# A change to a kernel

A Trainium2 kernel in raw Bass. Each change is traced through the code before it is run; then its result is given, and at the end why.

## The inputs

From the reference program:

~~~python
D_MODEL = 2048
BATCH = 1
SEQ = 256
DEPTH = 2
HEAD_DIM = 128
MIX_WIDTH = 2048
Q_BLOCK = 128
ROPE_THETA = 10000.0
EPS = 1e-6
MASKED = -1e30
FORCED = 1e9
NSA_HEADS = 8
NSA_KV_GROUPS = 2
NSA_CMP_LEN = 32
NSA_CMP_STRIDE = 16
NSA_CMP_HIDDEN = 256
NSA_SEL_LEN = 64
NSA_SEL_TOPN = 16
NSA_WINDOW = 512
DIFF_HEADS = 4
DIFF_QK_DIM = 64
DIFF_V_DIM = 128
DSA_HEADS = 12
DSA_KV_HEADS = 4
IDX_HEADS = 16
IDX_DIM = 64
DSA_TOPK_MAX = 256
MEM_HEADS = 4
MEM_LEN = 256
EVEN_SPLITS = (
    NSA_HEADS * HEAD_DIM,
    6 * NSA_KV_GROUPS * HEAD_DIM,
    NSA_HEADS * 3,
    NSA_HEADS * HEAD_DIM,
    DIFF_HEADS * 2 * DIFF_QK_DIM,
    DIFF_HEADS * 2 * DIFF_QK_DIM,
    DIFF_HEADS * DIFF_V_DIM,
    DIFF_HEADS * DIFF_V_DIM,
    MEM_HEADS * HEAD_DIM,
    MEM_HEADS * HEAD_DIM,
)
EVEN_IN = sum(EVEN_SPLITS)
ODD_IN = sum(ODD_SPLITS)
DEPTH_2 = 1
POOL_WIDTH = 1024
POOL_WINDOWS = (2, 4, 8, 16)
POOL_GROUPS = len(POOL_WINDOWS)
POOL_GROUP = POOL_WIDTH // POOL_GROUPS
def setup_inputs(seed=0):
    out = dict(first_inputs(seed))
    for name, value in second_inputs(seed + 1).items():
        if name != "x":
            out[name + "_2"] = value
    return out
def setup_inputs(seed=0):
    import zlib
    import numpy as np
    out = dict(_drawn_inputs(seed))
    spreads = {}
    factors = {'norm_gain': 3.049,
     'mem_norm_gain': 8.0,
     'mem_qk_gain': 8.0,
     'nsa_qk_gain': 8.0,
     'diff_qk_gain': 5.539,
     'diff_lambda': 7.103,
     'diff_subln_gain': 6.381,
     'dsa_qk_gain': 8.0,
     'g_mix_2': 4.806,
     'g_cross_2': 8.0,
     'g_mem_2': 8.0,
     'g_ffn_2': 64.0,
     'g_final_2': 7.839}
    for name, (base, spread) in spreads.items():
        noise = np.random.default_rng([zlib.crc32(name.encode()), seed]).standard_normal(out[name].shape)
        drawn = base * np.exp(spread * noise) if base else spread * noise
        out[name] = __import__('jax').numpy.asarray(drawn.astype(out[name].dtype))
    for name, factor in factors.items():
        out[name] = (out[name] * factor).astype(out[name].dtype)
    return out
~~~

## The kernel

This version passes the check below. Parts that the changes do not touch are left out, as marked.

~~~python
import math
from contextlib import ExitStack
import concourse.bass as bass
from concourse import mybir
import numpy as np
F32 = mybir.dt.float32
F32R = mybir.dt.float32r
BF16 = mybir.dt.bfloat16
I32 = mybir.dt.int32
U32 = mybir.dt.uint32
ALU = mybir.AluOpType
ACT = mybir.ActivationFunctionType
AX = mybir.AxisListType.X
P = 128
D = 2048
S = 256
NT = S // P
KC = D // P
DH = 128
# ... lines 20 to 22 left out
RAW = 4
COLS = 512
STEP_GZ, STEP_CI = 352, 368
N_CMP, CMP_STRIDE, CMP_LEN, CMP_HID = 15, 16, 32, 256
E1 = 128
# ... lines 28 to 70 left out
        self.src, self.shape = src, shape
# ... lines 72 to 75 left out
def build_in(nc, A, out, ctx):
    def sb(name, shape, dt=F32):
        return ctx.enter_context(nc.sbuf_tensor(name, shape, dt))
    def sem(name):
        return ctx.enter_context(nc.semaphore(name))
    ps = ctx.enter_context(nc.psum_tensor("ps", [P, 8, 512], F32))
# ... lines 82 to 85 left out
    raw = sb("raw", [P, RAW, 2048])
    w_hi = sb("w_hi", [P, 2, 2048], F32R)
    w_lo = sb("w_lo", [P, 2, 2048], F32R)
    c_hi = sb("c_hi", [P, 2, S], F32R)
    c_lo = sb("c_lo", [P, 2, S], F32R)
# ... lines 91 to 98 left out
    def W(off, *shape):
        n = int(np.prod(shape))
        assert off + n <= WORK, (off, shape)
        v = work[:, off:off + n]
        if len(shape) == 2:
            v = v.rearrange("p (a b) -> p a b", a=shape[0])
        elif len(shape) == 3:
            v = v.rearrange("p (a b c) -> p a b c", a=shape[0], b=shape[1])
        return v
    landed = [sem(f"landed{s}") for s in range(RAW)]
    hi_done = sem("hi_done")
    lo_done = sem("lo_done")
    item_used = sem("item_used")
# ... lines 112 to 118 left out
    both = sem("both")
# ... lines 120 to 140 left out
    rel_used = sem("rel_used")
    const_in = sem("const_in")
    mem_in = sem("mem_in")
    mem_half = sem("mem_half")
    late_in = sem("late_in")
    bank_done = sem("bank_done")
# ... lines 147 to 153 stand in the diff
    x_in = sem("x_in")
    fin_in = sem("fin_in")
    fin_sum = sem("fin_sum")
    fin_var = sem("fin_var")
    fin_sd = sem("fin_sd")
    dve_out = sem("dve_out")
# ... lines 160 to 162 left out
    gelu_done = sem("gelu_done")
# ... lines 164 to 173 left out
    hv_ready = sem("hv_ready")
# ... lines 175 to 177 left out
    flushed = sem("flushed")
    gate_ready = sem("gate_ready")
    gate_used = sem("gate_used")
    c_hi_done = sem("c_hi_done")
    c_lo_done = sem("c_lo_done")
# ... lines 183 to 188 left out
        def __init__(self, w, c0, c1, dst, step=COLS, order=(0, 1, 2, 3)):
# ... lines 190 to 280 left out
    QTR = 32
    PARTS = E1 // QTR
    order = [("U", 0), ("U", 1)]
    for q in range(PARTS):
        order.append(("V", q))
        if q + 2 < PARTS:
# ... lines 287 to 294 stand in the diff
            self.first, self.blocks, self.split = len(turn_counts) - 1, blocks, split
            for b, (_, outs) in enumerate(blocks):
                a, d = turn_counts[-1]
                n = len(outs)
                if split:
                    turn_counts.append((a + n, d + n))
                elif (self.first + b) % 2 == 0 and not dve_only:
# ... lines 302 to 311 left out
    def row_turn(src, gain, quarters=(0, 1, 2, 3), shift=0):
# ... lines 313 to 317 left out
        return Turn(blocks, split=True)
    units = []
    class Attention:
        def __init__(self, us, aside=False, spare=False):
# ... lines 322 to 324 left out
            self.rework = us[0]["kind"] in ("diff", "dilated")
            self.depth = 2 if self.rework or not aside else 1
            for n, u in enumerate(us, self.first):
                u["bank"], u["banks"] = (4 + n % 2, 2) if aside or spare else ((4, 5, 2, 3)[n % 4], 4)
# ... lines 329 to 381 left out
    ROPE_C = W(23952, 256)
# ... lines 383 to 424 left out
    plan["ad"] = Attention(plain_units(
        8, lambda h: DQT[:, h], lambda h: DKT[:, h],
        lambda h: (lambda c_: D_PROJ[:, c_, 3072 + h * DH:3072 + (h + 1) * DH]),
        lambda t, h: Y[:, t, h * DH:(h + 2) * DH], mask=mask2, causal_keys=True, kind="dilated"), aside=True)
# ... lines 429 to 440 left out
    TG = 8
    STEPS = S // TG
    CTS = [W(QTR * S * q, QTR, S) for q in range(2)]
    E1T = W(19936, S)
    E2T = W(20192, S)
    GT = W(20448, S)
# ... lines 447 to 458 stand in the diff
    V16 = W(12288, NT, 16, 16)
    I16F = W(12800, NT, 16, 16)
    CAND = W(13312, 8, 256)
    SC16 = W(15360, NT, 8, 16)
    CI16F = W(15616, NT, 8, 16)
# ... lines 464 to 471 left out
    plan["keys"] = Turn([([KEYS[:, t, 0] for t in range(NT)] + [KEYS[:, t, 1] for t in range(NT)],
                          [(W(19936, 2 * S), (0, P), (0, 2 * S), None)]),
                         ([KEYS[:, t, 2] for t in range(NT)], [(GT, (0, P), (0, S), None)])])
    mk_kept = nc.dram_tensor("mk_kept", (P, 4, S), F32, kind="Internal").ap()
    mv_kept = nc.dram_tensor("mv_kept", (P, NT, 512), F32, kind="Internal").ap()
# ... lines 477 to 484 left out
    def _(sp):
        for c, landing in ((0, mem_half), (D // 2, mem_in)):
            for t in range(NT):
                sp.dma_start(Y[:, t, c:c + D // 2], A["mem"][t * P:(t + 1) * P, c:c + D // 2]).then_inc(landing, 16)
        for n in range(n_static):
            it = items[n]
            if n == 0:
                sp.wait_ge(mem_half, 32)
            if n == 2:
                sp.wait_ge(mem_in, 32)
            if n >= RAW:
                sp.wait_ge(lo_done, n - RAW + 1)
            dst = raw[:, n % RAW, 0:it.size]
            sp.dma_start(dst, it.src).then_inc(landed[n % RAW], 16)
            if n == RAW - 1:
                for t in range(NT):
                    sp.dma_start(x[:, t], A["x"][0, t * P:(t + 1) * P]).then_inc(x_in, 16)
        uu = A["w_u_t"]
# ... lines 503 to 517 stand in the diff
                    sp.dma_start(raw[:, s], src[bass.ds(4 * i + (q * QTR + s), 1)].rearrange("a p c -> p (a c)")
                                 ).then_inc(landed[s], 16)
        for t in range(NT):
            sp.wait_ge(dve_out, t + 1)
            sp.dma_start(out[0, t * P:(t + 1) * P, 1024:2048], x[:, t, 1024:2048]).then_inc(out_done, 16)
# ... lines 523 to 533 left out
    class Steps:
        def __init__(self, eng, s):
            self.eng, self.s, self.n, self.phase = eng, s, 0, 0
            self.sq = 0
            self.pairs = 0
            self.hands = 0
        def done(self, ins):
            self.n += 1
            ins.then_inc(self.s, 1)
            self.eng.wait_ge(self.s, self.n)
        def meet(self):
            self.arrive()
            self.wait_all()
        def arrive(self):
            self.phase += 1
            self.eng.drain().then_inc(over, 1)
# ... lines 550 to 560 left out
        def pair_at(self, slot):
            self.pairs += 1
            self.eng.drain().then_inc(both, 1)
            yield from self.until(slot)
            self.eng.wait_ge(both, 2 * self.pairs)
        def pair(self):
            self.pairs += 1
            self.eng.drain().then_inc(both, 1)
            self.eng.wait_ge(both, 2 * self.pairs)
        def hand(self):
            self.eng.drain().then_inc(handed, 1)
# ... lines 572 to 583 left out
    def _(pe):
        st = Steps(pe, None)
# ... lines 586 to 608 left out
        def gemm(g, side=None, turned=None, turning=None):
            n_full = sum(w == g.step for w in g.widths)
            def group(i, q, width, turned=None, turning=None, order=(0, 1, 2, 3)):
                par = (g.first + q) % 2
                for j in range(4):
                    if turned:
                        pe.wait_ge(turn_dve, turn_counts[plan[turned].first + 2 * j + 2][1])
                    pe.wait_ge(lo_done, 4 * i + (4 * g.first + j + 1))
                    n = 4 * g.first + j
                    for k in range(4):
                        c = 4 * order[j] + k
                        for t in range(NT):
                            o = ps[:, 2 * par + t, 0:width]
                            hi, lo = hT_hi[:, c, t * P:(t + 1) * P], hT_lo[:, c, t * P:(t + 1) * P]
                            wh = w_hi[:, j % 2, k * width:(k + 1) * width]
                            wl = w_lo[:, j % 2, k * width:(k + 1) * width]
# ... lines 625 to 627 left out
                    mm.then_inc(item_used, 1)
# ... lines 629 to 639 left out
            pairs = n_full // 2 if n_full >= 4 and side is None and not turned and not turning else 0
# ... lines 641 to 655 left out
        def out_part(g, p, rows=None, ahead=0, turning=None, side=None):
# ... lines 657 to 660 left out
            for m, (j, c, begins, ends) in enumerate(steps):
# ... lines 662 to 670 left out
                for k in range(4):
                    for t in range(NT):
                        o = ps[:, 2 * ((g.first + n_sum) % 2) + t, :]
                        hi, lo = hT_hi[:, 4 * j + k, t * P:(t + 1) * P], hT_lo[:, 4 * j + k, t * P:(t + 1) * P]
                        wh, wl = w_hi[:, n % 2, k * COLS:(k + 1) * COLS], w_lo[:, n % 2, k * COLS:(k + 1) * COLS]
# ... lines 676 to 703 left out
        def scores(n):
# ... lines 705 to 708 left out
            for i in range(2):
                o = ps[:, u["bank"], i * w:(i + 1) * w]
                if u["mask"] is not None:
                    pe.matmul(o, identb[:], u["mask"][:, u["tile"], 0:w], start=(i == 0), stop=False,
                              skip_group_check=True)
                    mm = pe.matmul(o, u["q"][i], u["k"][i][:, 0:w], start=False, stop=True, skip_group_check=True)
                else:
                    mm = pe.matmul(o, u["q"][i], u["k"][i][:, 0:w], start=(i == 0), stop=True,
                                   skip_group_check=True)
# ... lines 718 to 788 left out
        def cmp_gemm(side):
            for j in range(2):
                pe.wait_ge(evac_act, cmp_act0 - 1 + j)
                pe.wait_ge(evac_dve, cmp_dve0 - 1 + j)
                for q in range(4):
# ... lines 794 to 796 left out
                    for l in range(8):
# ... lines 798 to 801 left out
                        first, last = q + l == 0, q == 3 and l == 7
# ... lines 803 to 807 left out
        def first_side():
# ... lines 809 to 813 left out
            yield from turn_steps(plan["raw"])
# ... lines 815 to 826 left out
            for j in range(2):
                for g in range(2):
                    for c in range(2):
                        mm = pe.matmul(ps[0:N_CMP, 7, (2 * j + g) * P:(2 * j + g + 1) * P],
                                       CHT[:, j, c, g * 16:g * 16 + N_CMP], W2[:, j, c], start=(c == 0), stop=(c == 1),
                                       skip_group_check=True)
# ... lines 833 to 959 left out
        out_part(g_out2, 1, rows="y2", ahead=2, turning=("mem2", (3, 5, 6)))
# ... lines 961 to 973 left out
        for j in range(4):
            n = 4 * co_first + j
            pe.wait_ge(lo_done, n + 1)
            for t in range(NT):
# ... lines 978 to 980 left out
                for k in range(4):
                    hi, lo = hT_hi[:, k, t * P:(t + 1) * P], hT_lo[:, k, t * P:(t + 1) * P]
                    wh, wl = w_hi[:, n % 2, k * 512:(k + 1) * 512], w_lo[:, n % 2, k * 512:(k + 1) * 512]
# ... lines 984 to 986 left out
            mm.then_inc(item_used, 1)
# ... lines 988 to 1008 left out
        for g in range(4):
# ... lines 1010 to 1012 left out
            for j in range(4):
                n = 4 * (pq_first + g) + j
                pe.wait_ge(lo_done, n + 1)
                if g == 0:
                    pe.wait_ge(turn_dve, turn_counts[plan["x4"].first + 2 * j + 2][1])
                for k in range(4):
                    for c in range(4):
# ... lines 1020 to 1022 left out
                        last = j == 3 and k == 3
                        kc = 4 * j + k
                        pe.matmul(o, w_hi[:, n % 2, a:a + P], hT_hi[:, kc], start=first, stop=False,
                                  skip_group_check=True)
                        pe.matmul(o, w_hi[:, n % 2, a:a + P], hT_lo[:, kc], start=False, stop=False,
                                  skip_group_check=True)
                        mm = pe.matmul(o, w_lo[:, n % 2, a:a + P], hT_hi[:, kc], start=False, stop=last,
                                       skip_group_check=True)
                mm.then_inc(item_used, 1)
# ... lines 1032 to 1039 left out
        def activations(i, s, q):
            pe.wait_ge(lo_done, 4 * i + (u_first[q] + s + 1))
            if q > 0:
                pe.wait_ge(sums_done, 4 * i + ((q - 1) * QTR + s + 1))
                for k0 in range(0, KC, 2):
                    for k in (k0, k0 + 1):
                        pe.matmul(ps[:, s % 2, :], w_hi[:, s % 2, k * P:(k + 1) * P],
                                  hT[:, k].rearrange("p n t -> p (n t)"), start=(k == 0), stop=False,
                                  skip_group_check=True)
                    for k in (k0, k0 + 1):
                        mm = pe.matmul(ps[:, s % 2, 0:S], w_lo[:, s % 2, k * P:(k + 1) * P], hT_hi[:, k], start=False,
                                       stop=(k == KC - 1), skip_group_check=True)
                mm.then_inc(item_used, 1)
                return
            pe.wait_ge(gelu_done, 4 * i + (s + 1))
            o = ps[:, s % 2, 0:S]
            for k in range(KC):
                wh, wl = w_hi[:, s % 2, k * P:(k + 1) * P], w_lo[:, s % 2, k * P:(k + 1) * P]
                pe.matmul(o, wh, hT_hi[:, k], start=(k == 0), stop=False)
# ... lines 1059 to 1079 stand in the diff
                ch, cl = c_hi[:, s % 2, t * P:(t + 1) * P], c_lo[:, s % 2, t * P:(t + 1) * P]
# ... lines 1081 to 1111 stand in the diff
                activations(i, s, 0)
        st.take()
        turn(plan["keys"])
        pe.drain().then_inc(gate_ready, 2)
# ... lines 1116 to 1132 stand in the diff
                for s in range(RAW):
# ... lines 1134 to 1145 stand in the diff
    ANG_R, ANG_CS = W(18528, NT, 2, 16), W(19648 + 32, NT, 2, 16)
    def sm(a, n=1):
        return small[:, a:a + n]
    def hv(ap, h):
        return ap.rearrange("p (h d) -> p h d", h=h)
    def head_jobs(t, c0, n, dh, g, scale=1.0, rope=True, step=None):
        step = step or n
        return [(t[:, tile, c0 + h * dh:c0 + (h + step) * dh], step, dh, g, scale, rope, tile)
                for h in range(0, n, step) for tile in range(NT)]
# ... lines 1155 to 1160 left out
    J_aq = head_jobs(A_PROJ, 0, 8, DH, 0, SCALE, step=4)
    J_cmp = [(KCN[0:N_CMP], 2, DH, 1, 1.0, True, "cmp")]
    ROPE_A = W(24240, NT, 256)
    J_c = head_jobs(C_PROJ, 0, 12, DH, 0, SCALE, step=6) + head_jobs(C_PROJ, 1536, 4, DH, 1)
# ... lines 1165 to 1169 left out
    def _(act):
        st = Steps(act, act_step)
# ... lines 1172 to 1179 left out
        def split(q, s, size):
            if not isinstance(q, int) or 4 * q + s >= 2:
                act.wait_ge(item_used, 4 * q + (s - 1))
            act.wait_ge(landed[s], 16 * q + 16)
            act.activation(w_hi[:, s % 2, 0:size], raw[:, s, 0:size], ACT.Copy).then_inc(hi_done, 1)
# ... lines 1185 to 1189 left out
        def ahead(n, last=False):
# ... lines 1191 to 1201 left out
        def gemm(g, side=None, turned=None, turning=None, rows=None):
            def evac(i):
                if g.adds:
                    return
                act.wait_ge(item_used, 4 * (g.first + i) + 4)
# ... lines 1207 to 1209 left out
                act.activation(dst, ps[:, 2 * par, 0:w], ACT.Copy, scale=sm(NR)).then_inc(evac_act, 1)
# ... lines 1211 to 1224 left out
        def out_part(g, p, rows=None, fore=0, turning=None, side=None):
# ... lines 1226 to 1249 left out
        def turn_steps(T):
            for b, (srcs, outs) in enumerate(T.blocks):
# ... lines 1252 to 1257 left out
                elif n % 2 == 0:
                    act.wait_ge(turn_ready, n + 1)
                    for dst, (r0, r1), (c0, c1), scale in outs:
# ... lines 1261 to 1263 left out
                        act.activation(dst, src, ACT.Copy, scale=scale or 1.0).then_inc(turn_act, 1)
# ... lines 1265 to 1380 left out
            yield from turn_steps(plan["raw"])
# ... lines 1382 to 1624 left out
        out_part(g_out2, 1, rows="y2", fore=2, turning=("mem2", (3, 5, 6)))
# ... lines 1626 to 1666 left out
        def pq_evac(g):
            act.wait_ge(item_used, 4 * (pq_first + g) + 4)
            act.activation(PQT[:, 4 * g:4 * g + 2], ps[:, 2 * (g % 2), :].rearrange("p (a t) -> p a t", a=2),
                           ACT.Copy).then_inc(evac_act, 1)
        def take_scores(g):
            act.wait_ge(key_ready, 2 * g + 1)
            act.activation(SC[:, 0, 4 * g:4 * g + 4], ps[:, 4 + 2 * g % 4, :].rearrange("p (a t) -> p a t", a=4),
                           ACT.Copy).then_inc(key_act, 1)
# ... lines 1675 to 1687 left out
        act.drain().then_inc(gelu_done, 2)
        st.meet()
        def activate(i, s, q):
            c = CTS[q % 2][:, bass.ds(4 * i + s, 1)].rearrange("p a t -> p (a t)")
            if q > 0:
                act.wait_ge(sums_done, 4 * i + ((q - 1) * QTR + s + 3))
                act.activation(c, c, ACT.Gelu_apprx_tanh).then_inc(gelu_done, 1)
                return
            act.wait_ge(item_used, 4 * i + (u_first[q] + s + 1))
# ... lines 1697 to 1707 stand in the diff
                    act.activation(SC16, SC16, ACT.Exp)
# ... lines 1709 to 1718 stand in the diff
        LOOPS = QTR // RAW
        settle()
# ... lines 1721 to 1774 stand in the diff
        act.activation(sm(144), sm(145), ACT.Sqrt)
        for t in range(NT):
            for b in range(4 * t, 4 * t + 4):
                act.wait_ge(fin_add, b + 1)
                act.activation(W(512 * b, 512), x[:, t, (b % 4) * 512:(b % 4 + 1) * 512], ACT.Square,
# ... lines 1780 to 1782 left out
        for t in range(NT):
            act.wait_ge(fin_r, t + 1)
            act.wait_ge(fin_mul, 2 * t + 2)
            act.activation(x[:, t, 0:1024], XG[:, t], ACT.Copy, scale=sm(136 + t)).then_inc(act_out, 1)
# ... lines 1787 to 1798 left out
    def _(dve):
        st = Steps(dve, dve_step)
        done = st.done
# ... lines 1802 to 1804 left out
        def split(q, s, size):
            dve.wait_ge(hi_done, 4 * q + (s + 1))
            dve.tensor_tensor(w_lo[:, s % 2, 0:size], raw[:, s, 0:size], w_hi[:, s % 2, 0:size].bitcast(F32),
                              ALU.subtract).then_inc(lo_done, 1)
# ... lines 1809 to 1813 left out
        def ahead(n, last=False):
# ... lines 1815 to 1825 left out
        def gemm(g, side=None, turned=None, turning=None, normed=False):
            def evac(i):
                dve.wait_ge(item_used, 4 * (g.first + i) + 4)
                par, w = (g.first + i) % 2, g.widths[i]
                if g.adds:
                    for t in range(NT):
                        xs = x[:, t, i * g.step:i * g.step + w]
# ... lines 1833 to 1851 left out
        def out_part(g, p, rows=None, fore=0, turning=None, side=None):
            first, sum0, steps = g.part(p)
            n_sum = sum0
            def evac(m):
                dve.wait_ge(item_used, first + m + 1)
                for t in range(NT):
                    xs = x[:, t, steps[m][1] * COLS:(steps[m][1] + 1) * COLS]
# ... lines 1859 to 1874 left out
        def norm_part(slot, short):
            if slot == (1 if short else 3):
                norms[0] += 1
                dve.wait_ge(norm_sum, 2 * norms[0])
                dve.tensor_scalar(sm(NSUM, 2), sm(NSUM, 2), 1.0 / D, EPS, ALU.mult, ALU.add).then_inc(norm_var, 1)
# ... lines 1880 to 1886 left out
        def turn_steps(T):
            for b, (srcs, outs) in enumerate(T.blocks):
                n = T.first + b
                if T.split:
                    for m, (hi, lo, (c0, c1), gain) in enumerate(outs):
                        dve.wait_ge(turn_act, turn_counts[n + 1][0])
                        src = ps[:, 4 + n % 4, c0:c1]
                        if gain is None:
                            dve.tensor_tensor(lo, src, hi.bitcast(F32), ALU.subtract).then_inc(turn_dve, 1)
# ... lines 1896 to 1921 left out
                    dve.tensor_reduce(sm(NEG + 2 * (n % 4), 2), hv(ps[:, units[n]["bank"], 0:2 * w], 2), AX, ALU.max,
                                      negate=True).then_inc(m_ready, 1)
# ... lines 1924 to 1970 left out
        def rotate_steps(src, dst, n, dh, C, Sn, r=None, rows=P, ta=TA, tb=TB_):
# ... lines 1972 to 2104 left out
            yield from turn_steps(plan["raw"])
# ... lines 2106 to 2394 left out
        out_part(g_out2, 1, rows="y2", fore=2, turning=("mem2", (3, 5, 6)))
# ... lines 2396 to 2408 left out
        for j in range(4):
            ahead(4 * co_first + j, j == 3)
            dve.wait_ge(item_used, 4 * co_first + j + 1)
            for t in range(NT):
                xs = x[:, t, j * 512:(j + 1) * 512]
# ... lines 2414 to 2418 left out
        dve.tensor_scalar(sm(NSUM, 2), sm(NSUM, 2), 1.0 / D, EPS, ALU.mult, ALU.add).then_inc(norm_var, 1)
# ... lines 2420 to 2431 left out
        def pq_evac(g):
            dve.wait_ge(item_used, 4 * (pq_first + g) + 4)
# ... lines 2434 to 2495 left out
        for g in range(4):
            for j in range(4):
# ... lines 2498 to 2506 left out
                elif g > 1 or j > 2 and g > 0:
# ... lines 2508 to 2512 left out
        LOOPS = QTR // RAW
        def u_split(i, s, q):
            split(i + (u_first[q] // 4 + (s + 2) // 4), (s + 2) % 4, 2048)
        settle()
        spent = 0.0
        for n in range(QTR - 2):
            u_split(n // 4, n % 4, 0)
# ... lines 2520 to 2524 left out
        u_split(LOOPS - 1, RAW - 2, 0)
        st.pair()
        for t in range(NT):
            done(dve.tensor_reduce(MXK[:, t], SC16[:, t], AX, ALU.add))
            done(dve.reciprocal(MXK[:, t], MXK[:, t]))
            done(dve.tensor_tensor(hv(KEYS[:, t, 2], 8), SC16[:, t], MXK[:, t].unsqueeze(2).broadcast_to([P, 8, 16]),
                                   ALU.mult))
        st.hand()
        dve.drain().then_inc(sums_done, 1)
        turn(plan["keys"])
# ... lines 2535 to 2659 stand in the diff
            done(dve.tensor_reduce(sm(136 + t), sm(128 + 4 * t, 4), AX, ALU.add))
            dve.tensor_scalar(sm(136 + t), sm(136 + t), 1.0 / D, EPS, ALU.mult, ALU.add).then_inc(fin_var, 1)
        def inverse(t):
            dve.wait_ge(fin_sd, t + 1)
            dve.reciprocal(sm(136 + t), sm(138 + t)).then_inc(fin_r, 1)
# ... lines 2665 to 2686 left out
    rows = [a.pop("mem_norm_gain")[None], a.pop("norm_gain")] + [
        a.pop(k) for k in ("g_mix_2", "g_mem_2", "g_cross_2", "g_ffn_2")]
# ... lines 2689 to 2695 left out
    def cut(w, step=COLS):
        rows, width = w.shape
# ... lines 2698 to 2707 left out
    for c0, c1, step in ((EM, EVEN_IN, COLS), (EB, EM, COLS), (EA_KV, EA_G, COLS), (0, EA_KV, COLS), (EA_G, EB, STEP_GZ)):
        a[f"even_w.{c0}"] = cut(w[:, c0:c1], step)
    w = a.pop("odd_w_in")[0]
    for c0, c1, step in ((OM, ODD_IN, COLS), (OI, OZ, STEP_CI), (0, OI, COLS), (OZ, OM, COLS)):
# ... lines 2712 to 2729 left out
~~~

## The check

Each version is built for the chip and then run in the instruction-level simulator with its race detector on. The run must end, and the outputs must be finite and agree with the reference within bounds. A version can fail by a data race, a semaphore race, a deadlock, NaN or inf, wrong values, a read of memory that it has not written, or a refusal by the build. The simulator fills memory that was never written with NaN and refuses most reads of bytes that still belong to an earlier tile.

## Change 1, to the kernel above

~~~diff
--- before.py
+++ after.py
@@ -147,7 +147,10 @@
     quarter_sq = sem("quarter_sq")
     rows_act = sem("rows_act")
     rows_dve = sem("rows_dve")
-    c_used = sem("c_used")
+    kept = sem("kept")
+    gates_out = sem("gates_out")
+    gates_in = sem("gates_in")
+    weighed = sem("weighed")
     fin_add = sem("fin_add")
     fin_mul = sem("fin_mul")
     fin_r = sem("fin_r")
@@ -287,8 +290,8 @@
             order.append(("U", q + 2))
     u_first = [n_static + QTR * order.index(("U", q)) for q in range(PARTS)]
     v_first = [n_static + QTR * order.index(("V", q)) for q in range(PARTS)]
-    HALVED, HLOOPS = PARTS - 2, QTR // RAW // 2
-    c_first = [QTR * (q + (q > HALVED)) for q in range(PARTS)]
+    LASTU = PARTS - 2
+    c_first = [QTR * q for q in range(PARTS)]
     turn_counts = [(0, 0)]
     class Turn:
         def __init__(self, blocks, split=False, dve_only=False):
@@ -447,12 +450,18 @@
     IOTA = W(20704, P)
     def WB(off, *shape):
         return W(off, int(np.prod(shape)) // 2).bitcast(BF16)
-    hot_r = WB(16384, 2, TG, P).rearrange("p (b t r) -> p b t r", b=2, t=TG)
-    hot_e = WB(17408, 2, TG, QTR).rearrange("p (b t e) -> p b t e", b=2, t=TG)
-    hot_g = WB(17664, 2, 3, TG, QTR).rearrange("p (b n t e) -> p b n t e", b=2, n=3, t=TG)
-    GATES = WB(18432, 3, S).rearrange("p (n t) -> p n t", n=3)
-    E1B, E2B, IOTA_B = WB(18816, S), WB(18944, S), WB(19072, P)
-    REST = W(19136, 2, S)
+    TP = TG // 2
+    hot_r = WB(16384, 2, TP, P, 2).rearrange("p (b u r j) -> p b u r j", b=2, u=TP, j=2)
+    hot_e = WB(17408, 2, TP, E1, 2).rearrange("p (b u e j) -> p b u e j", b=2, u=TP, j=2)
+    hot_g = WB(18432, 2, TP, 3, E1, 2).rearrange("p (b u n e j) -> p b u n e j", b=2, u=TP, n=3, j=2)
+    GATES = WB(21504, S // 2, 3, 2).rearrange("p (u n j) -> p u n j", n=3, j=2)
+    E1B, E2B = [WB(21888 + 128 * k, S // 2, 2).rearrange("p (u j) -> p u j", j=2) for k in range(2)]
+    IOTA_B = WB(22144, P, 2).rearrange("p (r j) -> p r j", j=2)
+    REST = W(22272, 2, S)
+    KEPT = PARTS - 1
+    STAGE = W(22784, 2, KEPT * QTR * TG)
+    GBUF = W(16384, STEPS, QTR, TG)
+    gates_kept = nc.dram_tensor("gates_kept", (P, KEPT, STEPS, QTR * TG), F32, kind="Internal").ap()
     PQT = W(0, KC, S)
     SKT = W(4096, 2, P)
     SC = W(8192, NT, 16, P)
@@ -503,15 +512,6 @@
         vv = A["w_v_2"][0].rearrange("(r c) d -> c r d", c=E1)
         for n, (what, q) in enumerate(order):
             base, src = n_static + QTR * n, uu if what == "U" else vv
-            if (what, q) == ("V", HALVED):
-                for k in range(2):
-                    with sp.Fori(0, HLOOPS) as i:
-                        for s in range(RAW):
-                            sp.wait_ge(lo_done, 4 * i + (base + 16 * k + s - RAW + 1))
-                            rows = src[bass.ds(8 * i + (q * QTR + 2 * s), 2)][:, :, 1024 * (1 - k):1024 * (2 - k)]
-                            sp.dma_start(raw[:, s].rearrange("p (a c) -> p a c", a=2), rows.rearrange("a p c -> p a c")
-                                         ).then_inc(landed[s], 16)
-                continue
             with sp.Fori(0, QTR // RAW) as i:
                 for s in range(RAW):
                     sp.wait_ge(lo_done, 4 * i + (base + s - RAW + 1))
@@ -1059,21 +1059,24 @@
                 pe.matmul(o, wh, hT_lo[:, k], start=False, stop=False)
                 mm = pe.matmul(o, wl, hT_hi[:, k], start=False, stop=(k == KC - 1))
             mm.then_inc(item_used, 1)
-        def dense(i, s, g, bank=2):
-            n = g * STEPS + s + 1
+        def dense(i, s):
+            n = s + 1
             b = s % 2
             pe.wait_ge(rows_ready, 4 * i + n)
             pe.wait_ge(hot_ready, 4 * i + n)
             pe.wait_ge(gate_used, 4 * i + n)
+            pe.wait_ge(kept, 4 * i + n)
             for k in range(TG):
-                o = ps[:, bank + b, k * QTR:(k + 1) * QTR]
+                o = ps[:, 2 + 2 * b + k // 4, (k % 4) * E1:(k % 4 + 1) * E1]
                 for n in range(3):
-                    mm = pe.matmul(o, hot_r[:, b, k], hot_g[:, b, n, k], start=n == 0, stop=n == 2)
+                    mm = pe.matmul(o, hot_r[:, b, k // 2, :, k % 2], hot_g[:, b, k // 2, n, :, k % 2],
+                                   start=n == 0, stop=n == 2)
             mm.then_inc(gate_ready, 1)
         def outputs(i, s, q, first, last):
             pe.wait_ge(lo_done, 4 * i + (v_first[q] + s + 1))
             pe.wait_ge(c_lo_done, 4 * i + (c_first[q] + s + 1))
-            fresh = range(8) if q == 0 else range(4) if q <= HALVED else (2, 3)
+            fresh = range(8) if q == 0 else range(2) if q <= LASTU else ()
+            ends = range(2) if q < LASTU else range(8) if q > LASTU else ()
             for b in range(8):
                 t, n = b // 4, b % 4
                 o = ps[:, b, :]
@@ -1081,31 +1084,10 @@
                 wh, wl = w_hi[:, s % 2, n * 512:(n + 1) * 512], w_lo[:, s % 2, n * 512:(n + 1) * 512]
                 pe.matmul(o, ch, wh, start=first and b in fresh, stop=False, skip_group_check=True)
                 pe.matmul(o, ch, wl, start=False, stop=False, skip_group_check=True)
-                mm = pe.matmul(o, cl, wh, start=False,
-                               stop=last and (q == PARTS - 1 or b < 4), skip_group_check=True)
-                if last and b < 7:
+                mm = pe.matmul(o, cl, wh, start=False, stop=last and b in ends, skip_group_check=True)
+                if last and b < 7 and b in ends:
                     mm.then_inc(bank_done, 1)
             mm.then_inc(item_used, 1)
-        def half_outputs(i, s, k, first=False):
-            pe.wait_ge(lo_done, 4 * i + (v_first[HALVED] + 16 * k + s + 1))
-            for j in range(2):
-                if j == 1:
-                    if first and k == 1:
-                        pe.wait_ge(flushed, 4 * HALVED + 2)
-                    dense(i + 4 * k, s, PARTS - 1, 2 * k)
-                pe.wait_ge(c_lo_done, 8 * i + (c_first[HALVED] + 32 * k + 2 * s + j + 1))
-                for t in (1, 0):
-                    if first and k == 1 and j + t == 0:
-                        pe.wait_ge(gate_used, STEPS * (PARTS - 1) + 16 + 2)
-                    for m in range(2):
-                        o = ps[:, 4 * t + 2 * (1 - k) + m, :]
-                        ch, cl = c_hi[:, j, t * P:(t + 1) * P], c_lo[:, j, t * P:(t + 1) * P]
-                        a = 1024 * j + 512 * m
-                        wh, wl = w_hi[:, s % 2, a:a + 512], w_lo[:, s % 2, a:a + 512]
-                        pe.matmul(o, ch, wh, start=first and j == 0 and t == 0, stop=False, skip_group_check=True)
-                        pe.matmul(o, ch, wl, start=False, stop=False, skip_group_check=True)
-                        mm = pe.matmul(o, cl, wh, start=False, stop=False, skip_group_check=True)
-                mm.then_inc(item_used if j else c_used, 1)
         LOOPS = QTR // RAW
         with pe.Fori(0, LOOPS) as i:
             for s in range(RAW):
@@ -1116,17 +1098,9 @@
         with pe.Fori(0, LOOPS) as i:
             for s in range(RAW):
                 activations(i, s, 1)
-                dense(i, s, 0)
+                dense(i, s)
         st.meet()
         for q in range(PARTS):
-            if q == HALVED:
-                for k in range(2):
-                    for s in range(RAW):
-                        half_outputs(0, s, k, s == 0)
-                    with pe.Fori(1, HLOOPS) as i:
-                        for s in range(RAW):
-                            half_outputs(i, s, k)
-                continue
             for s in range(RAW):
                 outputs(0, s, q, s == 0, False)
             with pe.Fori(1, LOOPS - 1) as i:
@@ -1134,12 +1108,11 @@
                     outputs(i, s, q, False, False)
             for s in range(RAW):
                 outputs(LOOPS - 1, s, q, False, s == RAW - 1)
-            if q < HALVED:
-                pe.wait_ge(flushed, 4 * q + 2)
+            if q < LASTU:
+                pe.wait_ge(flushed, 2 * q + 2)
                 with pe.Fori(0, LOOPS) as i:
                     for s in range(RAW):
                         activations(i, s, q + 2)
-                        dense(i, s, q + 1)
                 st.meet()
     NSUM, NSD, NR = 186, 188, 190
     SS, RR, NEG, RSUM, RINV, LAMC, M8 = 0, 64, 132, 140, 148, 156, 168
@@ -1697,11 +1670,25 @@
             act.activation(c, ps[:, s % 2, 0:S], ACT.Gelu_apprx_tanh).then_inc(gelu_done, 1)
         def u_split(i, s, q):
             split(i + (u_first[q] // 4 + (s + 2) // 4), (s + 2) % 4, 2048)
+        def keep(i, s):
+            act.wait_ge(gate_ready, 4 * i + (s + 3))
+            act.wait_ge(gates_out, 64 * i + 16 * (s + 1))
+            act.activation(STAGE[:, s % 2].rearrange("p (e t) -> p e t", t=TG),
+                           ps[:, 2 + 2 * (s % 2):4 + 2 * (s % 2), :].rearrange("p a (t e) -> p e (a t)", t=TG // 2)[:, QTR:E1],
+                           ACT.Copy).then_inc(kept, 1)
+            act.wait_ge(kept, 4 * i + (s + 3))
+            act.dma_start(gates_kept[:, :, bass.ds(4 * i + s, 1)].rearrange("p q a x -> p (q a) x"),
+                          STAGE[:, s % 2].rearrange("p (q x) -> p q x", q=KEPT)).then_inc(gates_out, 16)
+        def fetch(q):
+            act.dma_start(GBUF.rearrange("p a e t -> p (a e t)"), gates_kept[:, q - 1].rearrange("p a x -> p (a x)")
+                          ).then_inc(gates_in, 16)
         def u_part(q):
             with act.Fori(0, LOOPS - 1) as i:
                 for s in range(RAW):
                     u_split(i, s, q)
                     activate(i, s, q)
+                    if q == 1:
+                        keep(i, s)
             for s in range(RAW):
                 if q == 0 and s == RAW - 2:
                     st.pair()
@@ -1709,10 +1696,12 @@
                 if s < RAW - 1 or q == 0:
                     u_split(LOOPS - 1, s, q)
                 activate(LOOPS - 1, s, q)
+                if q == 1:
+                    keep(LOOPS - 1, s)
                 if q == 0 and s == RAW - 2:
                     st.pair()
         def high(i, s, q):
-            if not isinstance(i, int) or 4 * i + s >= 2 or q > HALVED and s == 1:
+            if not isinstance(i, int) or 4 * i + s >= 2 or q > LASTU:
                 act.wait_ge(item_used, 4 * i + (v_first[q] + s - 1))
             act.activation(c_hi[:, s % 2], CTS[q % 2][:, bass.ds(4 * i + s, 1)].rearrange("p a t -> p (a t)"),
                            ACT.Copy).then_inc(c_hi_done, 1)
@@ -1721,54 +1710,45 @@
         u_part(0)
         turn(plan["keys"])
         st.pair()
+        act.drain().then_inc(kept, 2)
+        act.drain().then_inc(gates_out, 32)
         u_part(1)
         st.meet()
-        def half_high(i, s, k, j):
-            if j == 0:
-                act.wait_ge(c_used, 4 * i + (16 * k + s))
-            elif not isinstance(i, int) or 16 * k + 4 * i + s > 0:
-                act.wait_ge(item_used, 4 * i + (v_first[HALVED] + 16 * k + s))
-            act.activation(c_hi[:, j], CTS[HALVED % 2][:, bass.ds(8 * i + (2 * s + j), 1)].rearrange("p a t -> p (a t)"),
-                           ACT.Copy).then_inc(c_hi_done, 1)
-        def half_step(i, s, k, end=False):
-            half_high(i, s, k, 1)
-            split(i + (v_first[HALVED] // 4 + 4 * k + (s + 1) // 4), (s + 1) % 4, 2048)
-            if not (end and s == 3):
-                half_high(i + (s + 1) // 4, (s + 1) % 4, k, 0)
-            elif k == 0:
-                half_high(0, 0, 1, 0)
+        act.wait_ge(gates_out, 32 + 16 * STEPS)
+        fetch(1)
         for q in range(PARTS):
             def v_step(i, s, last):
                 if not (last and s == 3):
                     high(i + (s + 1) // 4, (s + 1) % 4, q)
-                if not (last and (s >= 2 and q == PARTS - 1 or s == 3)):
+                elif q == LASTU:
+                    high(0, 0, q + 1)
+                if not (last and (s >= 2 and q == PARTS - 1 or s == 3 and q != LASTU)):
                     split(i + (v_first[q] // 4 + (s + 2) // 4), (s + 2) % 4, 2048)
-            if q == HALVED:
-                half_high(0, 0, 0, 0)
-                for k in range(2):
-                    with act.Fori(0, HLOOPS - 1) as i:
-                        for s in range(RAW):
-                            half_step(i, s, k)
-                    for s in range(RAW):
-                        half_step(HLOOPS - 1, s, k, True)
-                continue
-            if q > HALVED:
-                act.wait_ge(gate_used, STEPS * PARTS + 2)
-                act.wait_ge(c_used, QTR)
-            high(0, 0, q)
-            if q > HALVED:
-                split(v_first[q] // 4, 1, 2048)
+            if q <= LASTU:
+                high(0, 0, q)
+                u_split(LOOPS - 1, RAW - 1, q + 1)
+            else:
                 act.dma_start(GFIN, A["g_final_2"].partition_broadcast(P)).then_inc(fin_in, 16)
-            if q < HALVED:
-                u_split(LOOPS - 1, RAW - 1, q + 1)
             for s in range(RAW):
                 v_step(0, s, False)
-            with act.Fori(1, LOOPS - 1) as i:
+            if q == 1:
+                act.wait_ge(weighed, 16 + QTR)
+                fetch(3)
+            if q == 0:
+                with act.Fori(1, 6) as i:
+                    for s in range(RAW):
+                        v_step(i, s, False)
+                act.wait_ge(weighed, 16)
+                fetch(2)
                 for s in range(RAW):
-                    v_step(i, s, False)
+                    v_step(LOOPS - 2, s, False)
+            else:
+                with act.Fori(1, LOOPS - 1) as i:
+                    for s in range(RAW):
+                        v_step(i, s, False)
             for s in range(RAW):
                 v_step(LOOPS - 1, s, True)
-            if q < HALVED:
+            if q < LASTU:
                 split(LOOPS - 1 + v_first[q] // 4 + 1, 1, 2048)
                 u_part(q + 2)
                 st.meet()
@@ -2535,125 +2515,125 @@
         dve.drain().then_inc(gate_used, 2)
         u_split(LOOPS - 1, RAW - 1, 0)
         st.pair()
-        def hots(i, s, g):
-            dve.wait_ge(gate_ready, 4 * i + (g * STEPS + s + 1))
-            tokens = bass.ds(4 * TG * i + TG * s, TG)
-            dve.tensor_tensor(hot_e[:, s % 2], IOTA_B[:, g * QTR:(g + 1) * QTR].unsqueeze(1).broadcast_to([P, TG, QTR]),
-                              E2B[:, tokens].unsqueeze(2).broadcast_to([P, TG, QTR]), ALU.is_equal
+        def hots(i, s):
+            dve.wait_ge(gate_ready, 4 * i + (s + 1))
+            pairs = bass.ds(4 * TP * i + TP * s, TP)
+            dve.tensor_tensor(hot_e[:, s % 2], IOTA_B.unsqueeze(1).broadcast_to([P, TP, E1, 2]),
+                              E2B[:, pairs].unsqueeze(2).broadcast_to([P, TP, E1, 2]), ALU.is_equal
                               ).then_inc(hv_ready, 1)
-            dve.tensor_tensor(hot_r[:, s % 2], IOTA_B.unsqueeze(1).broadcast_to([P, TG, P]),
-                              E1B[:, tokens].unsqueeze(2).broadcast_to([P, TG, P]), ALU.is_equal
+            dve.tensor_tensor(hot_r[:, s % 2], IOTA_B.unsqueeze(1).broadcast_to([P, TP, P, 2]),
+                              E1B[:, pairs].unsqueeze(2).broadcast_to([P, TP, P, 2]), ALU.is_equal
                               ).then_inc(rows_ready, 1)
-            dve.wait_ge(hv_ready, 4 * i + (g * STEPS + s + 1))
-            dve.tensor_tensor(hot_g[:, s % 2], hot_e[:, s % 2].unsqueeze(1).broadcast_to([P, 3, TG, QTR]),
-                              GATES[:, :, tokens].unsqueeze(3).broadcast_to([P, 3, TG, QTR]), ALU.mult
+            dve.wait_ge(hv_ready, 4 * i + (s + 1))
+            dve.tensor_tensor(hot_g[:, s % 2], hot_e[:, s % 2].unsqueeze(2).broadcast_to([P, TP, 3, E1, 2]),
+                              GATES[:, pairs].unsqueeze(3).broadcast_to([P, TP, 3, E1, 2]), ALU.mult
                               ).then_inc(hot_ready, 1)
-        def weigh(i, s, g, bank=2):
-            dve.wait_ge(gate_ready, 4 * i + (g * STEPS + s + 3))
-            c = CTS[g % 2][:, :, bass.ds(4 * TG * i + TG * s, TG)]
-            dve.tensor_tensor(c, c, ps[:, bank + s % 2, 0:TG * QTR].rearrange("p (t e) -> p e t", t=TG), ALU.mult
-                              ).then_inc(gate_used, 1)
+        def weigh(i, s):
+            dve.wait_ge(gate_ready, 4 * i + (s + 3))
+            c = CTS[0][:, :, bass.ds(4 * TG * i + TG * s, TG)]
+            dve.tensor_tensor(c, c, ps[:, 2 + 2 * (s % 2):4 + 2 * (s % 2), :].rearrange(
+                "p a (t e) -> p e (a t)", t=TG // 2)[:, 0:QTR], ALU.mult).then_inc(gate_used, 1)
+        def weigh_pair(i, s):
+            c = CTS[1][:, bass.ds(8 * i + 2 * s, 2)].rearrange("p a (n t) -> p a n t", t=TG)
+            dve.tensor_tensor(c, c, GBUF[:, :, bass.ds(8 * i + 2 * s, 2)].rearrange("p n a t -> p a n t"), ALU.mult
+                              ).then_inc(weighed, 1)
+        def weigh_item(i, s, q):
+            dve.wait_ge(gelu_done, 4 * i + (2 + QTR * q + s + 1))
+            c = CTS[q % 2][:, bass.ds(4 * i + s, 1)].rearrange("p a (n t) -> p (a n) t", t=TG)
+            dve.tensor_tensor(c, c, GBUF[:, :, bass.ds(4 * i + s, 1)].rearrange("p n a t -> p (n a) t"), ALU.mult
+                              ).then_inc(weighed, 1)
         def add_halves(i, s, q):
             dve.wait_ge(item_used, 4 * i + (u_first[q] + s + 1))
             dve.tensor_reduce(CTS[q % 2][:, bass.ds(4 * i + s, 1)].rearrange("p a t -> p (a t)"),
                               ps[:, s % 2, :].rearrange("p (n t) -> p t n", n=2), AX, ALU.add).then_inc(sums_done, 1)
-        def weave(q, g):
+        def weave():
             def step(i, s, last=False):
-                more = not (last and s == RAW - 1)
-                if more:
-                    hots(i + (s + 1) // RAW, (s + 1) % RAW, g)
-                    u_split(i, s, q)
-                elif g == HALVED:
-                    hots(0, 0, g + 1)
-                add_halves(i, s, q)
-                weigh(i, s, g)
-            hots(0, 0, g)
+                if not (last and s == RAW - 1):
+                    hots(i + (s + 1) // RAW, (s + 1) % RAW)
+                    u_split(i, s, 1)
+                add_halves(i, s, 1)
+                weigh(i, s)
+            hots(0, 0)
             with dve.Fori(0, LOOPS - 1) as i:
                 for s in range(RAW):
                     step(i, s)
             for s in range(RAW):
                 step(LOOPS - 1, s, True)
+        def u_part(q):
+            def step(i, s, last=False):
+                if not (last and s == RAW - 1):
+                    u_split(i, s, q)
+                add_halves(i, s, q)
+                if s > 0:
+                    weigh_item(i, s - 1, q)
+                elif not isinstance(i, int) or i > 0:
+                    weigh_item(i - 1, RAW - 1, q)
+            dve.wait_ge(gates_in, 16 * q)
+            for s in range(RAW):
+                step(0, s)
+            with dve.Fori(1, LOOPS - 1) as i:
+                for s in range(RAW):
+                    step(i, s)
+            for s in range(RAW):
+                step(LOOPS - 1, s, True)
+            weigh_item(LOOPS - 1, RAW - 1, q)
         dve.drain().then_inc(sums_done, 1)
-        dve.tensor_copy(IOTA_B, IOTA)
-        dve.tensor_copy(E1B, E1T)
-        dve.tensor_copy(E2B, E2T)
-        done(dve.tensor_copy(GATES[:, 0], GT))
-        done(dve.tensor_tensor(REST[:, 0], GT, GATES[:, 0], ALU.subtract))
-        done(dve.tensor_copy(GATES[:, 1], REST[:, 0]))
-        done(dve.tensor_tensor(REST[:, 1], REST[:, 0], GATES[:, 1], ALU.subtract))
-        done(dve.tensor_copy(GATES[:, 2], REST[:, 1]))
-        weave(1, 0)
-        st.meet()
-        def half_low(i, s, k, j):
-            dve.wait_ge(c_hi_done, 8 * i + (c_first[HALVED] + 32 * k + 2 * s + j + 1))
-            dve.tensor_tensor(c_lo[:, j], CTS[HALVED % 2][:, bass.ds(8 * i + (2 * s + j), 1)].rearrange("p a t -> p (a t)"),
-                              c_hi[:, j].bitcast(F32), ALU.subtract).then_inc(c_lo_done, 1)
-        def half_step(i, s, k, end=False):
-            g = PARTS - 1
-            closing = end and s == 3
-            half_low(i, s, k, 1)
-            if k == 1 and isinstance(i, int) and i + s == 0:
-                for b in (2, 3):
-                    xs = x[:, 0, b * 512:(b + 1) * 512]
-                    dve.wait_ge(item_used, v_first[HALVED] + 16)
-                    dve.tensor_tensor(xs, xs, ps[:, b, :], ALU.add).then_inc(flushed, 1)
-            if not (closing and k == 1):
-                hots(i + 4 * k + (s + 1) // 4, (s + 1) % 4, g)
-            else:
-                weigh(i + 4 * k, s, g, 2 * k)
-            split(i + (v_first[HALVED] // 4 + 4 * k + (s + 1) // 4), (s + 1) % 4, 2048)
-            if not closing:
-                half_low(i + (s + 1) // 4, (s + 1) % 4, k, 0)
-            elif k == 0:
-                half_low(0, 0, 1, 0)
-            if not (closing and k == 1):
-                weigh(i + 4 * k, s, g, 2 * k)
+        dve.tensor_copy(IOTA_B, IOTA.unsqueeze(2).broadcast_to([P, P, 2]))
+        dve.tensor_copy(E1B, E1T.rearrange("p (u j) -> p u j", j=2))
+        dve.tensor_copy(E2B, E2T.rearrange("p (u j) -> p u j", j=2))
+        GT2, REST2 = GT.rearrange("p (u j) -> p u j", j=2), REST.rearrange("p k (u j) -> p k u j", j=2)
+        done(dve.tensor_copy(GATES[:, :, 0], GT2))
+        done(dve.tensor_tensor(REST2[:, 0], GT2, GATES[:, :, 0], ALU.subtract))
+        done(dve.tensor_copy(GATES[:, :, 1], REST2[:, 0]))
+        done(dve.tensor_tensor(REST2[:, 1], REST2[:, 0], GATES[:, :, 1], ALU.subtract))
+        done(dve.tensor_copy(GATES[:, :, 2], REST2[:, 1]))
+        weave()
+        st.meet()
         for q in range(PARTS):
-            def low_c(i, s):
+            def low_c(i, s, q=q):
                 dve.wait_ge(c_hi_done, 4 * i + (c_first[q] + s + 1))
                 dve.tensor_tensor(c_lo[:, s % 2], CTS[q % 2][:, bass.ds(4 * i + s, 1)].rearrange("p a t -> p (a t)"),
                                   c_hi[:, s % 2].bitcast(F32), ALU.subtract).then_inc(c_lo_done, 1)
             def v_step(i, s, last):
                 if not (last and s == 3):
                     low_c(i + (s + 1) // 4, (s + 1) % 4)
-                if not (last and (s >= 2 and q == PARTS - 1 or s == 3)):
+                elif q == LASTU:
+                    low_c(0, 0, q + 1)
+                if not (last and (s >= 2 and q == PARTS - 1 or s == 3 and q != LASTU)):
                     split(i + (v_first[q] // 4 + (s + 2) // 4), (s + 2) % 4, 2048)
-            if q == HALVED:
-                half_low(0, 0, 0, 0)
-                for k in range(2):
-                    if k:
-                        for s in range(RAW):
-                            half_step(0, s, 1)
-                    with dve.Fori(k, HLOOPS - 1) as i:
-                        for s in range(RAW):
-                            half_step(i, s, k)
-                    for s in range(RAW):
-                        half_step(HLOOPS - 1, s, k, True)
-                continue
-            low_c(0, 0)
-            if q < HALVED:
+            if q <= LASTU:
+                low_c(0, 0)
                 u_split(LOOPS - 1, RAW - 1, q + 1)
-            else:
-                split(v_first[q] // 4, 1, 2048)
             for s in range(RAW):
                 v_step(0, s, False)
-            with dve.Fori(1, LOOPS - 1) as i:
+            if q == 0:
                 for s in range(RAW):
-                    v_step(i, s, False)
+                    v_step(1, s, False)
+                dve.wait_ge(gates_in, 16)
+                with dve.Fori(0, 4) as i:
+                    for s in range(RAW):
+                        v_step(i + 2, s, False)
+                        weigh_pair(i, s)
+                for s in range(RAW):
+                    v_step(LOOPS - 2, s, False)
+            else:
+                with dve.Fori(1, LOOPS - 1) as i:
+                    for s in range(RAW):
+                        v_step(i, s, False)
             for s in range(RAW):
                 v_step(LOOPS - 1, s, True)
             def bank_ends(b):
                 if b < 7:
-                    dve.wait_ge(bank_done, 7 * (q - (q > HALVED)) + b + 1)
+                    dve.wait_ge(bank_done, 2 * min(q, LASTU) + b + 1)
                 else:
                     dve.wait_ge(item_used, v_first[q] + QTR)
                 xs = x[:, b // 4, (b % 4) * 512:(b % 4 + 1) * 512]
                 return dve.tensor_tensor(xs, xs, ps[:, b, :], ALU.add)
-            if q < HALVED:
-                for b in range(4):
+            if q < LASTU:
+                for b in range(2):
                     bank_ends(b).then_inc(flushed, 1)
                 split(LOOPS - 1 + v_first[q] // 4 + 1, 1, 2048)
-                weave(q + 2, q + 1)
+                u_part(q + 2)
                 st.meet()
         def variance(t):
             dve.wait_ge(fin_sum, 4 * t + 4)
~~~

### Trace

1. Hunks in order.
 - Semaphores: `c_used` goes. `kept`, `gates_out`, `gates_in` and `weighed` arrive.
 - `HALVED`/`HLOOPS` become `LASTU` = 2, and `c_first` = 32q.
 - Work map: paired bf16 `hot_r`, `hot_e`, `hot_g`, `GATES`, `E1B`, `E2B`, `IOTA_B`; plus `REST`, `STAGE`, `GBUF` and DRAM `gates_kept`.
 - SP: the half-item loads go.
 - PE: `dense` makes 128 columns per token in banks 2-3 or 4-5, only during U1. `outputs` changes `fresh`/`ends`, and `half_outputs` goes.
 - ACT: `keep`, `fetch`, initial credits, and uniform `v_step` with an early `high(0, 0, q + 1)`.
 - DVE: paired `hots`, `weigh`, `weigh_pair`, `weigh_item`, `weave`, `u_part`, `low_c`, `bank_ends`.

2. Work map in floats. `hot_r` 16384-17408, `hot_e` 17408-18432, `hot_g` 18432-21504, `GATES` to 21888, `E1B`/`E2B` to 22144, `IOTA_B` to 22272, `REST` to 22784, `STAGE` to 24320, `GBUF` 16384-24576. `ROPE_A` already reaches 24752, so the assert in `W` holds. `hot_g` covers `E1T`, `E2T`, `GT` and `IOTA` (19936-20832). Is any of these read after `hots(0, 0)`? DVE copies them into 21504 and up before `weave()`, and the `done` chain follows on the same queue. That closes. Where `GFIN` and `KEYS` lie is left out.

3. Shapes. `hot_e` gets [P,4,128,2] from `IOTA_B.unsqueeze(1)` and `E2B[:, pairs].unsqueeze(2)`, which agree. `hot_g` is [P,4,3,128,2]. Input `hot_e` folds to steps 256, 0, 1, and `GATES` folds (u n) to step 2, then 0, then 1, so each has three free dims after folding. How the builder folds them is not printed. The `dense` operands are [P,128] with step 2, and the output is 128 columns inside one bank. `weigh` sees "p e (a t)", where 4*128 = 512 joins the two banks, sliced to [P,32,8] like `c`. `keep` copies [P,96,8], and `STAGE` reads back as q*256 + a*8 + t, matching `GBUF[n, e, t]`. These agree.

4. V phases. The order is U0 U1 V0 U2 V1 U3 V2 V3. Banks 2-7 start at V0 and accumulate through V3; banks 0-1 restart at V1 and V2. `bank_done` counts 2, 2, 0, 7, and `2 * min(q, LASTU) + b + 1` gives 5..11 at q = 3. `flushed` is 2q+2. For V2 into V3, `v_step(7, 3, True)` calls `high(0, 0, 3)` and splits item 1, and DVE mirrors it with `low_c(0, 0, 3)` at `c_first[3]` = 96. For q = 3, `high` always waits `item_used` >= item-1, so the two `c_hi` slots are free. Closed.

5. Gate fetches. `fetch(1)` waits `gates_out` >= 32 + 512, the full total of 32 DMAs, after the meet. `weigh_pair` gives 16 increments during V0, and ACT waits `weighed` 16 after `v_step` 5. DVE's sixteenth pair needs only `fetch(1)`, `high(6,0)` and the splits that ACT has already issued, so there is no cycle. `weigh_item` 0 of U2 waits gelu_done 67 = 2 + 64 + 1, which is right. `fetch(3)` waits 48 = 16 + 32. Closed.

6. `kept` and `gate_used` both start at 2. `dense` 2 waits for 3 on each, that is `keep` 0 and `weigh` 0. `keep` n waits `kept` n+3 before its own DMA, so the copy has landed. Closed.

7. `gates_out`, first trips. ACT adds 32 with a drain. `keep` 0 waits 16, copies `STAGE[:, 0]` and issues DMA 0 (+16). `keep` 1 waits `64 * i + 16 * (s + 1)` = 32, which the credit alone meets, and issues DMA 1 (+16) with nothing waiting for DMA 0. `keep` 2 waits 48, then overwrites `STAGE[:, 0]`. Can 48 arrive with DMA 0 unfinished? Both DMAs add to one semaphore. The Trainium skill (DMA: Bandwidth & Descriptors) says each of up to 16 engines posts its own +1, that completion is not FIFO per issuing engine, and that two DMAs in flight on one semaphore can satisfy a wait before the earlier one has landed. For example, 10 from DMA 0 plus 6 from DMA 1 give 48. A different line might order DMA 0 before DMA 1: between them ACT has `u_split`, `activate`, `gate_ready` and `kept` waits, none of which depends on DMA 0. So it stays open.

8. Middle and last trips. `keep` n waits 16(n+1) against 32 + 16n issued, so up to two DMAs are outstanding every time, through n = 31. By contrast, `landed` has one semaphore per raw slot. Only the final 544 wait is exact. The same page also says a DMA semaphore must be 0 at first DMA use; the drain makes it 32.

9. PSUM readers. After `gate_ready` 4i+s+3, DVE `weigh` reads banks 2+2b and 3+2b, columns 0:32 of each token, and ACT `keep` reads the same banks, columns 32:128. Is there an order between them? `activate` waits `sums_done` from `add_halves`, which precedes `weigh`, so `keep` is not behind `weigh`; `weigh` waits for nothing of `keep`. Both may be released by the same `gate_ready` increment. The Trainium skill (PSUM — Partial Sum Buffer) says that two engines on one bank and quadrant collide even when both read and the columns differ. This is a second hazard. Neither access writes, so an ordinary read/write race check would not see it.

10. Weighing. Capacity, counts and phases close. The open places are the shared `gates_out` wait, met by increments of two unordered DMAs from `keep` 2 on, and the two-engine read of one bank pair from `keep` 0 on. The first is ambiguous on its face whatever the timing. The second depends on overlap and on read/read conflicts being counted. The forecast is a semaphore race on `gates_out`, with the bank conflict as the alternative.

Verdict before the run: it fails with a semaphore race (chance of passing: 24 in 100).

### Result

The version failed with a data race.

~~~text
PsumBankConflict: PSUM bank conflict (core 0): Activation READ(ps) and the earlier DVE READ(ps) both use PSUM bank 2, partitions 0-31, and nothing orders them: the earlier instruction is DVE instruction #1558 and engine Activation is only synchronized with DVE instructions through #1557.
Prior Instruction I-17728 : DVE TensorTensor out=[dt.float32@work_set:R[DVE_tmp_17733][[24928, 128], [256, 32], [1, 8]]] in=[dt.float32@work_set:R[DVE_tmp_17733][[24928, 128], [256, 32], [1, 8]], dt.float32@ps_set+1024:[[4096, 128], [1, 32], [128, 8]]] op=AluOpType.mult  update:S[gate_used]++1
Current Instruction I-13752 : ACT Activation wait:S[gates_out]>=R[Activation_tmp_13749] out=[dt.float32@work_set+22784:[[24928, 128], [1, 768]]] in=[dt.float32@ps_set+1056:[[4096, 128], [1, 96], [128, 8]], 0, 1, 0] func=ActivationFunctionType.Copy  update:S[kept]++1
~~~

## Trying a fix

Step 9 found it: `weigh`, DVE instruction #1558, and `keep`, I-13752, both read bank 2 unordered; ACT knows DVE only through #1557. `keep` must wait for its own `weigh` on `gate_used`. Steps 7 and 8's `gates_out` slip needs one counter per `STAGE` slot.

~~~diff
--- before.py
+++ after.py
@@ -149,5 +149,5 @@
     rows_dve = sem("rows_dve")
     kept = sem("kept")
-    gates_out = sem("gates_out")
+    gates_out = [sem(f"gates_out{b}") for b in range(2)]
     gates_in = sem("gates_in")
     weighed = sem("weighed")
@@ -1673,5 +1673,6 @@
         def keep(i, s):
             act.wait_ge(gate_ready, 4 * i + (s + 3))
-            act.wait_ge(gates_out, 64 * i + 16 * (s + 1))
+            act.wait_ge(gate_used, 4 * i + (s + 3))
+            act.wait_ge(gates_out[s % 2], 32 * i + 16 * (s // 2))
             act.activation(STAGE[:, s % 2].rearrange("p (e t) -> p e t", t=TG),
                            ps[:, 2 + 2 * (s % 2):4 + 2 * (s % 2), :].rearrange("p a (t e) -> p e (a t)", t=TG // 2)[:, QTR:E1],
@@ -1679,5 +1680,5 @@
             act.wait_ge(kept, 4 * i + (s + 3))
             act.dma_start(gates_kept[:, :, bass.ds(4 * i + s, 1)].rearrange("p q a x -> p (q a) x"),
-                          STAGE[:, s % 2].rearrange("p (q x) -> p q x", q=KEPT)).then_inc(gates_out, 16)
+                          STAGE[:, s % 2].rearrange("p (q x) -> p q x", q=KEPT)).then_inc(gates_out[s % 2], 16)
         def fetch(q):
             act.dma_start(GBUF.rearrange("p a e t -> p (a e t)"), gates_kept[:, q - 1].rearrange("p a x -> p (a x)")
@@ -1712,8 +1713,8 @@
         st.pair()
         act.drain().then_inc(kept, 2)
-        act.drain().then_inc(gates_out, 32)
         u_part(1)
         st.meet()
-        act.wait_ge(gates_out, 32 + 16 * STEPS)
+        for landed_out in gates_out:
+            act.wait_ge(landed_out, 8 * STEPS)
         fetch(1)
         for q in range(PARTS):
~~~

`weigh` n raises `gate_used` to n+3, exactly what `keep` n now awaits. It needs only `u_split` n from ACT, issued before `keep` n, so no cycle forms; `dense` n+2 still waits for both readers. Each slot counter starts at zero, has one DMA outstanding and ends at 16 times 16 = 256. The risks are one more semaphore, a register wait for zero on the first trip, and later V or `GBUF` faults that the run never reached. Chance of passing: 77 in 100.

The patched version passed the check.

The run confirms that the conflict is gone and that the counts close; no chip ran the patched version. The patch cures the fault, giving up only overlap of the two readers of one trip. No run tested the `gates_out` hunks alone. The forecast's "needs only `u_split` n from ACT" is false: `weigh` n also needs `dense` n, hence `keep` n-2, an earlier trip, so there is still no cycle. The "must wait" before the patch is too strict: the pair needs an order, and a wait of `weigh` n for `keep` n would give one too.

## Why change 1 failed

The deciding rule is in the message and in the Trainium skill (PSUM — Partial Sum Buffer): two engines on one bank and quadrant conflict, even read against read at disjoint columns. Before the change `weigh` was the only reader of the gate sums that `dense` leaves in PSUM. A chip can be harmed: the page measures `PSUM_COLLISION` and wrong data when such reads overlap.

The trace in hindsight. Step 9 found the reported pair, but step 10 ranked it below `gates_out`. The false assumption is that step 9's "an ordinary read/write race check would not see it" describes this check. The result shows that this check reports a PSUM bank conflict as a data race. Step 10's "depends on overlap" is false for this check as well: the message faults the pair because nothing orders it. Order also pointed there: the unordered pair exists from `keep` 0, while the shared count first matters at `keep` 2.

The `gates_out` fault of step 7 stands by the DMA page, but no run shows it alone. The patched version lacks it: with `gates_out[s % 2]`, slot use m = 2i + s // 2 waits 16m, which is every earlier DMA of that slot.

Step 8's "up to two" is too tight: the 16 missing increments could be spread over more DMAs. Its remark that the semaphore should start at 0 decided nothing in this result; the patched version drops that credit.

To carry over. When a change gives a second engine a read of a PSUM bank in the same quadrant, look for an order between the two readers, direct or through other waits, as well as between writer and reader. A shared release such as `gate_ready` puts them side by side, and disjoint columns do not help.
